# A change to a kernel

A Trainium2 kernel in raw Bass. Each change is traced through the code before it is run; then its result is given, and at the end why.

## The inputs

From the reference program:

~~~python
D_MODEL = 1024
BATCH = 1
SEQ = 256
DEPTH = 4
N_MIXERS = 3
HEAD_DIM = 64
RMS_EPS = 1e-6
NSA_HEADS = 16
NSA_GROUPS = 4
NSA_REP = NSA_HEADS // NSA_GROUPS
NSA_KV = NSA_GROUPS * HEAD_DIM
CMP_BLOCK = 32
CMP_STRIDE = 16
CMP_HIDDEN = 256
SLC_BLOCK = 64
SLC_TOPK = 16
WINDOW = 512
WIN_QBLOCK = 128
NSA_Q_CHUNK = 64
NSA_IN = NSA_HEADS * HEAD_DIM + 6 * NSA_KV + 3 * NSA_HEADS
NSA_SPLITS = [NSA_HEADS * HEAD_DIM + i * NSA_KV for i in range(7)]
MOBA_HEADS = 16
MOBA_BLOCK = 256
MOBA_TOPK = 3
MOBA_Q_CHUNK = 32
CONV_WIDTH = 3
D_FF = -(-8 * D_MODEL // (3 * 256)) * 256
DEPTH_2 = 2
MEM_LEN = 256
N_MIXERS_2 = 2
N_LAYERS_A = (DEPTH_2 + 1) // 2
N_LAYERS_B = DEPTH_2 // 2
MEM_HEADS = 4
MEM_HEAD_DIM = 128
MEM_W = MEM_HEADS * MEM_HEAD_DIM
CHUNK = 128
A_WIDTH = D_MODEL
A_GROUPS = 8
A_GROUP_DIM = A_WIDTH // A_GROUPS
MLA_HEADS = 8
Q_LORA = 512
KV_LORA = 256
NOPE_DIM = 128
ROPE_DIM = 64
V_DIM = 128
QK_DIM = NOPE_DIM + ROPE_DIM
ROPE_BASE = 10000.0
Q_BLOCK = 128
def setup_inputs(seed=0):
    out = dict(first_inputs(seed))
    for name, value in second_inputs(seed + 1).items():
        if name != "x":
            out[name + "_2"] = value
    return out
def setup_inputs(seed=0):
    import zlib
    import numpy as np
    out = dict(_drawn_inputs(seed))
    spreads = {}
    factors = {'mem_norm_g_2': 3.344,
     'mem_qn_g_2': 4.887,
     'mem_kn_g_2': 3.466,
     'a_ln_b_2': 2.711,
     'b_q_norm_g_2': 3.79,
     'b_qn_g_2': 3.256,
     'b_kn_g_2': 5.362,
     'moe_b_group_2': 3.065,
     'moe_b_expert_2': 3.12}
    for name, (base, spread) in spreads.items():
        noise = np.random.default_rng([zlib.crc32(name.encode()), seed]).standard_normal(out[name].shape)
        drawn = base * np.exp(spread * noise) if base else spread * noise
        out[name] = __import__('jax').numpy.asarray(drawn.astype(out[name].dtype))
    for name, factor in factors.items():
        out[name] = (out[name] * factor).astype(out[name].dtype)
    return out
~~~

## The kernel

This version passes the check below. Parts that the changes do not touch are left out, as marked.

~~~python
import math
from contextlib import ExitStack
import concourse.bass as bass
import numpy as np
from concourse import mybir
from concourse.alu_op_type import AluOpType as ALU
F32 = mybir.dt.float32
F32R = mybir.dt.float32r
BF16 = mybir.dt.bfloat16
I32 = mybir.dt.int32
ACT = mybir.ActivationFunctionType
AX = mybir.AxisListType.X
P = 128
T = 2
S = T * P
D = 1024
KD = D // P
PIECE = 2048
RING = 3
LOOKAHEAD = 2
FF = 256
SLOTS = 512
# ... lines 23 to 34 left out
WHOLE = 4
PER_TILE = (N_EXPERT - WHOLE) // 4
G_MIX, G_MEM, G_FFN, G_N1, G_N2 = 0, 32, 40, 72, 88
# ... lines 38 to 42 left out
        self.piece = 0
# ... lines 44 to 61 left out
        self.owed = 0
# ... lines 63 to 76 left out
def build(nc, a, out):
    ctx = ExitStack()
    with ctx:
        def sb(name, shape, dt=F32):
            return ctx.enter_context(nc.sbuf_tensor(name, shape, dt))
        def sem(name):
            return ctx.enter_context(nc.semaphore(name))
        bank = [ctx.enter_context(nc.psum_tensor(f"bank{i}", [P, 512], F32)) for i in range(8)]
        raw = sb("raw", [P, RING, PIECE])
        head = sb("head", [P, RING, PIECE], F32R)
        tail = sb("tail", [P, RING, PIECE], F32R)
# ... lines 88 to 102 left out
        slot_xh = over_tile("slot_xh", [P, 2, KD, P], at_z)
        slot_xl = over_tile("slot_xl", [P, 2, KD, P], at_z + 4 * 2 * D)
        pick = over_tile("pick", [P, T, SLOTS], at_qT)
        pickT = over_tile("pickT", [P, SLOTS // P, S], at_qT + 4 * T * SLOTS)
        row_h = over_tile("row_h", [P, T, KD, P], at_kT)
        row_l = over_tile("row_l", [P, T, KD, P], at_kT + 4 * T * D)
# ... lines 109 to 138 left out
        half = sb("half", [P, 32])
        freq = sb("freq", [P, ROPE // 2])
        rows = z[:, 0, 2 * D:2 * D + 2 * P].rearrange("p (a b) -> p a b", a=2)
# ... lines 142 to 232 left out
        head_made = sem("head_made")
        tail_made = sem("tail_made")
# ... lines 235 to 247 left out
        h_ready = sem("h_ready")
        output_ready = sem("output_ready")
# ... lines 250 to 258 left out
        probT_copied = sem("probT_copied")
        pv_ready = sem("pv_ready")
        o_ready = sem("o_ready")
        dve_step = sem("dve_step")
        act_step = sem("act_step")
        pool_step = sem("pool_step")
        x_loaded = sem("x_loaded")
        mem_loaded = sem("mem_loaded")
        early_rows_loaded = sem("early_rows_loaded")
        rows_loaded = sem("rows_loaded")
        small_loaded = sem("small_loaded")
        wide_loaded = sem("wide_loaded")
        w2_loaded = sem("w2_loaded")
        ws_loaded = sem("ws_loaded")
        stored = sem("stored")
# ... lines 274 to 347 left out
        half_head = sem("half_head")
# ... lines 349 to 352 left out
        y_tail = sem("y_tail")
        block = ctx.enter_context(nc.Block())
        def wait(eng, s, n):
            if not isinstance(n, int) or n > 0:
                eng.wait_ge(s, n)
# ... lines 358 to 486 left out
        def rows_of(x, y, s):
            return (x, y)[s // 2][:, s % 2, :, :].rearrange("p k n -> p (k n)")
# ... lines 489 to 497 left out
        def acc(t, hf):
            return bank[(4, 0)[hf] + t]
# ... lines 500 to 520 left out
        def probT_in(eng, n):
            wait(eng, probT_copied, n + 1)
# ... lines 523 to 603 left out
        width_of = []
# ... lines 605 to 610 left out
        def plan_in(w, k0, K, chunks, dst, gelu=False, back=1, defer=False, between=None, pick=None, at={}):
# ... lines 612 to 636 left out
        def raw_at(n):
            return raw[:, raw_slot[n], :] if raw_slot[n] < RING else raw_extra[raw_slot[n] - RING]
# ... lines 639 to 643 left out
        def _(sp):
            c = Tally()
            def load(n, dsts, srcs):
                wait(sp, tail_made, raw_last[n] + 1)
                for dst, src in zip(dsts, srcs):
                    sp.dma_start(dst, src).then_inc(piece_loaded[raw_slot[n]], 16)
            def gemm_in(w, k0, K, chunks, dst, gelu=False, back=1, defer=False, between=None, pick=None, at={}):
                kp = min(K, 4)
                m = kp // 2
                for c0, width in chunks:
                    for k in range(0, K, kp):
# ... lines 655 to 662 left out
                        else:
                            sp.dma_start(slot[:, 0:2], src[:, 0:2]).then_inc(first_loaded, 16)
# ... lines 665 to 673 left out
            def glu(units, up, down, loaded=None, between=nothing):
                def gate_up_piece(u, k0, slot):
                    to = raw[:, slot, :].rearrange("p (k g n) -> p k g n", k=4, g=2)
                    for w in range(2):
                        sp.dma_start(to[:, :, w, :], up(u, w, k0).rearrange("(k p) n -> p k n", p=P))\
                            .then_inc(piece_loaded[slot], 16)
                def down_piece(u, slot):
                    to = raw[:, slot, :].rearrange("p (k n) -> p k n", k=2)
                    for j in range(2):
                        sp.dma_start(to[:, j, :], down(u, j)).then_inc(piece_loaded[slot], 16)
                n = c.piece
                for i in range(2):
                    sp.wait_ge(tail_made, n + i - RING + 1)
# ... lines 687 to 690 left out
                with sp.Fori(1, units) as u:
                    m = 3 * u + (n - 3)
                    sp.wait_ge(tail_made, m - RING + 1)
                    gate_up_piece(u, 0, n % RING)
                    sp.wait_ge(tail_made, m - RING + 2)
                    gate_up_piece(u, 4, (n + 1) % RING)
                    sp.wait_ge(tail_made, m - RING + 3)
                    down_piece(u - 1, (n + 2) % RING)
                n += 3 * (units - 1)
                sp.wait_ge(tail_made, n - RING + 1)
# ... lines 701 to 703 left out
            def nsa_compress(j):
                if j:
                    sp.wait_ge(cmp_kv, j)
                for k in range(2):
                    for r in range(2):
                        sp.dma_start(w2k[:, k, r, :], a["nsa_cmp_k_w2"][j, k * P:(k + 1) * P, :]).then_inc(w2_loaded, 16)
                    sp.dma_start(w2v[:, k, :], a["nsa_cmp_v_w2"][j, k * P:(k + 1) * P, :]).then_inc(w2_loaded, 16)
                for name in ("nsa_cmp_k_w1", "nsa_cmp_v_w1"):
                    w = a[name][j].rearrange("(j p) n -> p j n", p=P)
                    for b in range(2):
                        slot = raw_at(c.piece).rearrange("p (k n) -> p k n", k=8)
                        load(c.piece, [slot[:, 0:4, :], slot[:, 4:8, :]],
# ... lines 716 to 722 stand in the diff
                                   (G_N2, a["norm2_g_2"], 16), (G_CQ, a["b_q_norm_g_2"], 4),
                                   (G_CQ + 4, a["b_kv_norm_g_2"], 2)):
                    sp.dma_start(g[at:at + n, :], src.rearrange("l (k p) -> (l k) p", p=P)).then_inc(rows_loaded, 16)
                for at, src, n in ((G_MQ, a["mem_qn_g_2"], 2), (G_MK, a["mem_kn_g_2"], 2),
                                   (G_BQ, a["b_qn_g_2"][:, 0:NOPE], 1), (G_BK, a["b_kn_g_2"][:, 0:NOPE], 1),
                                   (G_BS, a["a_b_s_2"][0], 8)):
                    sp.dma_start(g[at:at + n, :], src).then_inc(rows_loaded, 16)
                g = rows[:, 1, :]
                sp.dma_start(g[R_CONV:R_CONV + 24, :], a["conv_w"][0].rearrange("w (k p) -> (w k) p", p=P))\
                    .then_inc(rows_loaded, 16)
                for at, src in ((R_POSK, a["nsa_cmp_pos_k"]), (R_POSV, a["nsa_cmp_pos_v"])):
                    sp.dma_start(g[at:at + 32, :], src.rearrange("l (j i) d -> (l j) (i d)", i=2)).then_inc(rows_loaded, 16)
            def final_norm():
                c.h += 2
            def load_memory():
                sp.wait_ge(o_ready, 80)
                sp.dma_start(mem, a["mem_2"][0].rearrange("(t p) n -> p t n", p=P)).then_inc(mem_loaded, 16)
                sp.dma_start(side[:, 0, 0:D].rearrange("p (g s) -> p g s", g=8),
                             a["a_w_s_2"][0].rearrange("g t s -> t g s")).then_inc(ws_loaded, 16)
                for dst, src in ((final_gain, a["norm_final"].rearrange("(o n) -> o n", o=1)),
                                 (ln_gain, a["a_ln_g_2"]), (ln_bias, a["a_ln_b_2"])):
                    sp.dma_start(dst, src.broadcast_to([P, D])).then_inc(wide_loaded, 16)
            def moe(i):
                expert = {0: 0}
                def gate_up_piece(n, half):
                    to = raw_at(c.piece).rearrange("p (w k n) -> p w k n", w=2, k=4)
                    rows = "(k p) n -> p k n" if n < WHOLE else "(p k) n -> p k n"
                    if n == 1 and not half:
                        wait(sp, tail_made, raw_last[c.piece] + 1)
                        for hf, ready in enumerate((half_loaded, piece_loaded[raw_slot[c.piece]])):
                            for w, name in enumerate(("moe_w_gate_2", "moe_w_up_2")):
                                sp.dma_start(half_of(c.piece, hf)[:, w],
# ... lines 755 to 760 stand in the diff
                    c.piece += 1
                def down_piece(n):
                    to = raw_at(c.piece).rearrange("p (j n) -> p j n", j=2)
# ... lines 764 to 769 left out
                sp.wait_ge(experts_ranked, i + 1)
                for n in range(1, N_EXPERT):
                    expert[n] = sp.value_load(unit_expert[n:n + 1, 0:1], min_val=0, max_val=N_EXPERT - 1)
# ... lines 773 to 776 left out
                down_piece(N_EXPERT - 1)
                c.h += 4
            walk(plan | dict(setup=setup, late_setup=late_setup, load_memory=load_memory, gemm_in=gemm_in, gemm_out=gemm_out, glu=glu, nsa_compress=nsa_compress,
                             nsa=lambda j, w, chunk, dst: gemm_in(w, 0, KD, [chunk], dst),
# ... lines 781 to 789 stand in the diff
            def setup():
                pe.wait_ge(consts_made, 1)
                pe.wait_ge(early_rows_loaded, 16 * 2)
                nc.tensor.transpose(bank[0][:, 0:EARLY], rows[0:EARLY, 0, :], ident[0:EARLY, 0:EARLY]).then_inc(gains_banked, 1)
            def late_setup():
                pe.wait_ge(rows_loaded, 16 * 13)
                nc.tensor.transpose(bank[7][:, 0:124], rows[0:124, 0, :], ident[0:124, 0:124])
                nc.tensor.transpose(bank[7][:, 128:216], rows[0:88, 1, :], ident[0:88, 0:88]).then_inc(gains_banked, 1)
# ... lines 798 to 800 left out
            def four(blocks, m, free):
                for s, v in c.readers[c.at]:
                    pe.wait_ge(s, v)
                for q, b in enumerate(blocks):
# ... lines 805 to 809 left out
            def prep(src, K, gain, source, first=0):
                if source == "mem":
                    pe.wait_ge(mem_loaded, 16)
                elif source == "x":
                    pe.wait_ge(x_loaded, 16)
                elif source == "z":
                    pe.wait_ge(act_z_read, c.act_z)
                    pe.wait_ge(dve_z_read, c.dve_z)
                elif source == "o":
                    pe.wait_ge(o_ready, c.job)
                elif source == "mix":
                    pe.wait_ge(mixed_read, 2)
                if not first:
                    c.split_base = c.split
# ... lines 824 to 829 stand in the diff
                    four([src(t, k) for k in range(k0, k0 + n) for t in range(T)], P, [(split_tail, c.split)])
            def stats(src, width):
                c.norm += 1
            def three(y, x0, x1, cols, start, stop):
                nc.tensor.matmul(y, x0, cols(head), start=start, stop=False)
                nc.tensor.matmul(y, x0, cols(tail), start=False, stop=False)
                return nc.tensor.matmul(y, x1, cols(head), start=False, stop=stop)
# ... lines 837 to 841 left out
            def chunk_piece(k0, K, k, width, rows=range(4), at={}):
                kp = min(K, 4)
                pair = 2 * (c.chunk % 2)
                if c.piece:
                    pe.wait_ge(tail_made, c.piece + 1)
# ... lines 847 to 849 left out
                for kk in rows[0:kp]:
                    if not c.piece and kk == 2:
                        pe.wait_ge(tail_made, 1)
# ... lines 853 to 885 left out
            def out_half(k, t, last, splits, rows=range(2)):
                pe.wait_ge(split_tail, c.split_base + splits)
                pe.wait_ge(tail_made, c.piece + 1)
# ... lines 889 to 896 left out
            def out_of(t, last, splits, units=0):
                def run():
                    if units:
                        pe.wait_ge(prob_ready, 2 * (c.job + units))
                    out_half(0, t, last, splits)
                return run
            def gemm_out(w, K, first=0, between=None, begun=None, tiles=None, at={}):
# ... lines 904 to 909 left out
                for k in range(0 if begun is None else 4, K, 2):
                    pe.wait_ge(split_tail, c.split_base + k // 2 + 1)
                    pe.wait_ge(tail_made, c.piece + 1)
# ... lines 913 to 921 left out
                    for i, (kk, t, hf) in enumerate(order):
# ... lines 923 to 930 left out
                        if final and kk == 1 and i < 7:
                            ins.then_inc(output_ready, 1)
# ... lines 933 to 940 left out
            def glu(units, up, down, loaded=None, between=nothing):
# ... lines 942 to 958 left out
                def down_piece(slot, first, final, beside=None):
# ... lines 960 to 963 left out
                    for i, (j, t, hf) in enumerate(order):
# ... lines 965 to 973 left out
                        if final and j == 1 and i < 7:
                            ins.then_inc(output_ready, 1)
# ... lines 976 to 978 left out
                for i in range(2):
                    pe.wait_ge(tail_made, c.piece + 1)
# ... lines 981 to 983 left out
                def unit(u, first, beside=None):
# ... lines 985 to 987 left out
                    pe.wait_ge(tail_made, n + 1)
                    gate_up_piece(0, base % RING)
                    flip(u + (v0 - 1))
                    pe.wait_ge(tail_made, n + 2)
                    gate_up_piece(4, (base + 1) % RING)
                    pe.wait_ge(gated_tail, 2 * u + 2 * v0)
                    pe.wait_ge(tail_made, n + 3)
# ... lines 995 to 1004 left out
                pe.wait_ge(tail_made, c.piece + 1)
# ... lines 1006 to 1016 left out
            def attend(part, jobs, beside={}):
                flips_copied()
                units = units_of(jobs)
                for i in range(len(units) + 3):
                    if i < len(units):
                        unit, u = units[i], c.job + i
                        s = score_bank(part, u)
                        wait(pe, prob_ready, 2 * (u - 2))
# ... lines 1025 to 1041 left out
                    if i >= 3:
                        unit, u = units[i - 3], c.job + i - 3
                        probT_in(pe, u)
                        wait(pe, o_ready, u)
# ... lines 1046 to 1109 left out
            def nsa(j, w, chunk, dst):
# ... lines 1111 to 1129 left out
                def probsT(t):
                    def run():
                        pe.wait_ge(cmp_probs, j + 1)
                        for g in range(NSA_G):
                            ins = nc.tensor.transpose(bank[3 - t][:, g * P:(g + 1) * P],
                                                      pc[:, t, g, :, :].rearrange("p r c -> p (r c)"), ident[:, :])
                        ins.then_inc(cmp_probsT, 1)
                    return run
                def output(m):
                    def run():
                        t, f = m // 2, m % 2
                        pe.wait_ge(cmp_probsT_copied, T * (j + 1))
                        if m >= 2:
                            pe.wait_ge(cmp_out_copied, 4 * j + m - 1)
                        for g in (2 * f, 2 * f + 1):
                            ins = nc.tensor.matmul(bank[2 + m % 2][:, (g % 2) * 256:(g % 2) * 256 + 256], pcT[:, t, g, :],
                                                   vbd[:, g, :, :].rearrange("p r d -> p (r d)"), start=True, stop=True)
                        ins.then_inc(cmp_out, 1)
# ... lines 1148 to 1215 left out
            def gmlp(w, chunk, dst):
                pe.wait_ge(act_z_read, c.act_z)
                pe.wait_ge(dve_z_read, c.dve_z)
                def rows(k, r0, r1):
# ... lines 1220 to 1275 left out
            def moe(i):
                v0, c0 = c.unit, c.piece
                y0 = 8 * i
# ... lines 1279 to 1315 left out
                def gather(g, k0):
# ... lines 1317 to 1321 left out
                    wait(pe, slot_tails, 2 * KD * i + KD * g + k0)
# ... lines 1323 to 1349 left out
                def gate_up_piece(n, half, beside={}):
                    if n == 1 and not half:
                        pe.wait_ge(half_tail, i + 1)
                    else:
                        pe.wait_ge(tail_made, c.piece + 1)
                    r = c.piece % RING
                    for kk in range(4):
                        k = 4 * half + kk
                        if n == 1 and k == 2:
                            pe.wait_ge(tail_made, c.piece + 1)
# ... lines 1360 to 1377 left out
                def first_down(t, beside=None):
# ... lines 1379 to 1381 left out
                    for j in range(2):
                        if j:
                            pe.wait_ge(tail_made, c.piece + 1)
# ... lines 1385 to 1397 left out
                def first_tiles(beside):
                    pe.wait_ge(tail_made, c.piece + 1)
# ... lines 1400 to 1426 left out
                def down_piece(n, beside=None):
                    pe.wait_ge(gated_tail, 2 * v0 + jobs_before(n + 1))
                    pe.wait_ge(tail_made, c.piece + 1)
# ... lines 1430 to 1433 left out
                    elif n == last_of(1) + 1:
                        pe.wait_ge(y_tail, y0 + 2)
                    elif n == last_of(2) + 1:
                        pe.wait_ge(y_tail, y0 + 4)
# ... lines 1438 to 1440 left out
                    for j in range(2):
                        for s in tiles_of(n):
                            b = spot(n, s)
                            x0, x1 = ah[:, j, b * P:(b + 1) * P], al[:, j, b * P:(b + 1) * P]
                            for hf in range(2):
                                y = bank[2 * (s % 2) + hf][:, :]
                                at = j * D + hf * 512
                                nc.tensor.matmul(y, x0, head[:, r, at:at + 512], start=(n in firsts and j == 0),
                                                 stop=False, skip_group_check=True)
                                nc.tensor.matmul(y, x0, tail[:, r, at:at + 512], start=False, stop=False,
                                                 skip_group_check=True)
                                ins = nc.tensor.matmul(y, x1, head[:, r, at:at + 512], start=False,
                                                       stop=(n in lasts and j == 1), skip_group_check=True)
                        if j == 0 and beside:
                            beside()
                    ins.then_inc(piece_used, 1)
# ... lines 1457 to 1476 stand in the diff
                first_down(0, lambda: flip_of(1))
                spread_bases()
                first_down(1)
                for n in range(1, N_EXPERT):
# ... lines 1481 to 1514 left out
        def _(act):
            c = Tally()
            def make_head(n, width):
                act.wait_ge(piece_loaded[raw_slot[n]], 32 * raw_turn[n])
                wait(act, piece_used, n - RING + 1)
                nc.scalar.activation(head[:, n % RING, 0:width], raw_at(n)[:, 0:width], ACT.Copy).then_inc(head_made, 1)
            def step():
                n = c.piece + LOOKAHEAD
                if n < len(width_of):
                    make_head(n, width_of[n])
                c.piece += 1
            def deferred_step():
                n = c.piece + LOOKAHEAD - c.owed
                make_head(n, width_of[n])
                c.owed -= 1
            def load_table(func):
                nc.scalar.activation(table[:, c.tables:c.tables + 1], half[:, 0:1], func)
                c.tables += 1
# ... lines 1533 to 1540 stand in the diff
                act.wait_ge(gains_ready, 1)
            def late_setup():
                act.wait_ge(gains_banked, 2)
                nc.scalar.activation(gT[:, EARLY:124], bank[7][:, EARLY:124], ACT.Copy)
# ... lines 1545 to 1551 left out
            def prep(src, K, gain, source, first=0):
# ... lines 1553 to 1556 left out
                for k0, n in fills_of(K, gain, first):
# ... lines 1558 to 1572 left out
                    if source == "x" and k0 == 1:
                        act.wait_ge(first_loaded, 16)
                        nc.scalar.activation(head[:, 0, 0:1024], raw[:, 0, 0:1024], ACT.Copy).then_inc(first_head, 1)
                if source == "x":
                    act.wait_ge(piece_loaded[0], 32)
                    nc.scalar.activation(head[:, 0, 1024:2048], raw[:, 0, 1024:2048], ACT.Copy).then_inc(head_made, 1)
                    make_head(1, width_of[1])
            def stats(src, width):
                wait(act, h_ready, c.h)
                for t in range(T):
                    n = T * c.norm + t
                    wait(act, squares, n - 1)
# ... lines 1585 to 1611 left out
            def early_heads(f, b):
                def run():
                    act.wait_ge(fill_ready, c.fill + 1)
                    nc.scalar.activation(xh[:, 2 * f:2 * f + 2, :], bank[b][:, :].rearrange("p (k s) -> p k s", k=2), ACT.Copy)\
                        .then_inc(split_head, 1)
                    c.fill += 1
                    c.split += 1
                return run
# ... lines 1620 to 1629 left out
            def glu(units, up, down, loaded=None, between=nothing):
# ... lines 1631 to 1642 left out
                def head_of(u, m):
                    act.wait_ge(piece_loaded[m % RING], 32 * u + 32 * (m // RING + 1))
                    act.wait_ge(piece_used, 3 * u + (m - RING + 1))
                    nc.scalar.activation(head[:, m % RING, :], raw[:, m % RING, :], ACT.Copy).then_inc(head_made, 1)
# ... lines 1647 to 1664 left out
                unit(units - 1, base + 3 * (units - 1) + 1 < len(width_of))
# ... lines 1666 to 1681 left out
            def attend(part, jobs, beside={}):
                units = units_of(jobs)
                for i in range(len(units) + 3):
                    if i < len(units):
                        unit, u = units[i], c.job + i
                        wait(act, probT_ready, u - 3)
                        for t, ((lo, hi), (at, to)) in enumerate(zip(spans(unit), key_spans(unit))):
                            n = 2 * u + t
                            act.wait_ge(max_ready, 2 * u + 2)
                            if unit[t]["scale"]:
                                act.wait_ge(head_rstd, unit[t]["scale"][2])
                            nc.scalar.activation(probs(u)[:, lo:hi], score_bank(part, u)[:, at:to], ACT.Exp,
# ... lines 1694 to 1707 stand in the diff
            def memory_keys():
                flips([(s, d, m, 1.0) for s, d, m in flips_of_pairs(z, 1536, mkT, 4)])
            def nsa_blocks(j):
                act.wait_ge(gains_ready, 2)
# ... lines 1712 to 1755 left out
            def nsa(j, w, chunk, dst):
# ... lines 1757 to 1762 left out
                def values_out():
                    chunk_out(c.norm - 1, chunk, dst, False)
# ... lines 1765 to 1771 left out
                def probsT(t):
                    def run():
                        act.wait_ge(cmp_probsT, T * j + t + 1)
                        nc.scalar.activation(pcT[:, t, :, :], bank[3 - t][:, :].rearrange("p (g s) -> p g s", g=4), ACT.Copy)\
                            .then_inc(cmp_probsT_copied, 1)
# ... lines 1777 to 1786 left out
            def moba(w, chunk, dst):
                def values_out():
                    chunk_out(c.norm - 1, chunk, dst, False)
# ... lines 1790 to 1820 left out
            def gmlp(w, chunk, dst):
# ... lines 1822 to 1825 left out
                def first_turned():
                    early_heads(0, 3)()
                    load_table(ACT.Gelu)
                def values_out():
                    chunk_out(c.norm - 1, chunk, dst, True)
                    deferred_step()
                attend("gmlp", scores_of_memory(2), {4: first_turned, 5: early_heads(1, 2), 6: values_out})
# ... lines 1833 to 1848 left out
            def mla_queries(f):
# ... lines 1850 to 1855 left out
                for m, (t, n) in enumerate([(t, n) for t in range(T) for n in heads]):
# ... lines 1857 to 1862 left out
                flips(flips_mla()[2])
            def mla(w, chunk, dst, pick):
                c.piece += 1
                c.owed += 1
# ... lines 1867 to 1874 stand in the diff
                v0, c0 = c.unit, c.piece
                n0 = T * (c.norm - 1)
                def slot_heads_of(g, k0):
                    act.wait_ge(slots_gathered, KD * i + KD // 2 * g + k0 // 2 + 1)
                    for k in (k0, k0 + 1):
                        nc.scalar.activation(slots_in(g, k, slot_xh, xh), gather_bank(g, k).rearrange("p (s n) -> p s n", s=2), ACT.Copy,
                                             scale=gN2[:, i, k:k + 1]).then_inc(slot_heads, 1)
                def row_head(t):
                    nc.scalar.activation(row_h[:, t, :, :], h[:, t, :].rearrange("q (p k) -> q k p", k=KD), ACT.Copy)\
# ... lines 1884 to 1934 left out
                nc.scalar.activation(half_in(head, c0 + 3, 0), half_of(c0 + 3, 0), ACT.Copy).then_inc(half_head, 1)
                act.wait_ge(piece_loaded[raw_slot[c0 + 3]], 32 * raw_turn[c0 + 3])
                nc.scalar.activation(half_in(head, c0 + 3, 1), half_of(c0 + 3, 1), ACT.Copy).then_inc(head_made, 1)
# ... lines 1938 to 1944 left out
                for n in range(2, N_EXPERT):
# ... lines 1946 to 1965 left out
                    if c0 + 3 * n + 3 < len(width_of):
                        make_head(c0 + 3 * n + 3, width_of[c0 + 3 * n + 3])
# ... lines 1968 to 1983 left out
        def _(dve):
# ... lines 1985 to 1992 left out
            def make_tail(n, width):
                dve.wait_ge(head_made, n + 1)
                s = n % RING
                nc.vector.tensor_tensor(tail[:, s, 0:width], raw_at(n)[:, 0:width], head[:, s, 0:width].bitcast(F32),
                                        ALU.subtract).then_inc(tail_made, 1)
            def step():
                n = c.piece + LOOKAHEAD
                if n < len(width_of):
                    make_tail(n, width_of[n])
                c.piece += 1
            def deferred_step():
# ... lines 2004 to 2009 stand in the diff
                dve.wait_ge(gains_ready, 2)
            def last_setup(n):
                if n:
                    dve.wait_ge(sines_ready, 1)
# ... lines 2014 to 2016 left out
                    nc.vector.tensor_tensor(wrl, wr[:, :, :, :], wrh.bitcast(F32), ALU.subtract)\
# ... lines 2018 to 2033 left out
                link(nc.vector.tensor_scalar(ang[:, 1, :, :], ang[:, 1, :, :], magic, None, ALU.subtract))
# ... lines 2035 to 2042 left out
            def prep(src, K, gain, source, first=0):
# ... lines 2044 to 2066 left out
                if source == "x":
                    dve.wait_ge(head_made, 1)
                    nc.vector.tensor_tensor(tail[:, 0, 1024:2048], raw[:, 0, 1024:2048], head[:, 0, 1024:2048].bitcast(F32),
                                            ALU.subtract).then_inc(tail_made, 1)
# ... lines 2071 to 2103 left out
            def add_residual():
                for hf in range(2):
                    for t in range(T):
                        if 2 * hf + t < 3:
                            c.outputs += 1
                            dve.wait_ge(output_ready, c.outputs)
# ... lines 2110 to 2112 left out
                        nc.vector.tensor_tensor(x, x, bank[2 * t + hf][:, :], ALU.add).then_inc(h_ready, 1)
                c.h += 4
            def early_tails(f, b):
                def run():
                    dve.wait_ge(split_head, c.split + 1)
                    nc.vector.tensor_tensor(xl[:, 2 * f:2 * f + 2, :], bank[b][:, :].rearrange("p (k s) -> p k s", k=2),
                                            xh[:, 2 * f:2 * f + 2, :].bitcast(F32), ALU.subtract).then_inc(split_tail, 1)
                    c.fill += 1
                    c.split += 1
                return run
# ... lines 2123 to 2130 left out
            def glu(units, up, down, loaded=None, between=nothing):
# ... lines 2132 to 2139 left out
                def gated_tails(v, k0=8):
                    for t in range(T):
                        dve.wait_ge(gated_head, 2 * v + (t + 1))
                        x = xh[:, k0:k0 + 2, t * P:(t + 1) * P].bitcast(F32)
                        nc.vector.tensor_tensor(xl[:, k0:k0 + 2, t * P:(t + 1) * P],
                                                bank[6 + t][:, 0:2 * P].rearrange("p (j s) -> p j s", j=2), x,
                                                ALU.subtract).then_inc(gated_tail, 1)
                def tail_of(u, m):
                    dve.wait_ge(head_made, 3 * u + (m + 1))
                    s = m % RING
                    nc.vector.tensor_tensor(tail[:, s, :], raw[:, s, :], head[:, s, :].bitcast(F32), ALU.subtract)\
                        .then_inc(tail_made, 1)
# ... lines 2152 to 2198 left out
                            count(nc.vector.tensor_copy(cs[:, :, unit[0]["head"], :], score_bank(part, u)[:, 0:2 * w]
                                                        .rearrange("p (t x) -> p t x", t=T)[:, :, 0:NCMP]))
# ... lines 2201 to 2281 left out
            def nsa(j, w, chunk, dst):
                c.piece += 2
                c.owed += 2
                def values_out():
                    chunk_out(c.norm - 1, chunk, dst)
# ... lines 2287 to 2318 left out
                def output(m):
                    def run():
                        t, f = m // 2, m % 2
                        dve.wait_ge(cmp_out, 4 * j + m + 1)
                        dve.wait_ge(o_ready, c.job + output_at[m] - 3)
                        x = o[:, t, 512 * f:512 * (f + 1)]
                        nc.vector.tensor_tensor(x, x, bank[2 + m % 2][:, :], ALU.add).then_inc(cmp_out_copied, 1)
                        dve.wait_ge(cmp_out_copied, 4 * j + m + 1)
# ... lines 2327 to 2341 left out
            def moba(w, chunk, dst):
                def values_out():
                    chunk_out(c.norm - 1, chunk, dst)
# ... lines 2345 to 2366 left out
            def conv(half):
# ... lines 2368 to 2373 left out
                for f in range(2 * half, 2 * half + 2):
# ... lines 2375 to 2377 left out
                    nc.vector.tensor_tensor(xl[:, x:x + 2, :], y, xh[:, x:x + 2, :].bitcast(F32),
                                            ALU.subtract).then_inc(split_tail, 1)
                    c.split += 1
            def final_norm():
                dve.wait_ge(rstd_ready, c.norm)
                dve.wait_ge(wide_loaded, 48)
                for t in range(T):
                    n = T * (c.norm - 1) + t
                    nc.vector.scalar_tensor_tensor(h[:, t, :], h[:, t, :], rstd[:, n:n + 1], final_gain,
                                                   ALU.mult, ALU.mult).then_inc(h_ready, 1)
# ... lines 2388 to 2490 left out
                head_variance(16, 4, QK)
                flips(flips_mla()[2])
            def mla(w, chunk, dst, pick):
                c.piece += 1
# ... lines 2495 to 2502 stand in the diff
                v0, c0 = c.unit, c.piece
                n0 = T * (c.norm - 1)
                b4, b8, b44 = [P, T, N_GROUP], [P, T, PER_GROUP], [P, N_GROUP, N_GROUP]
                hot = rt[:, 2, :, 0:4]
# ... lines 2507 to 2511 left out
                def row_tail(t):
                    dve.wait_ge(row_heads, T * i + t + 1)
                    nc.vector.tensor_tensor(row_l[:, t, :, :], h[:, t, :].rearrange("q (p k) -> q k p", k=KD),
                                            row_h[:, t, :, :].bitcast(F32), ALU.subtract).then_inc(row_tails, 1)
                def choose_group():
# ... lines 2517 to 2524 left out
                    nc.vector.tensor_tensor(rt[:, 0, :, 0:4], G, over(r1[:, 0, :], b4, 2), ALU.subtract)\
# ... lines 2526 to 2626 left out
                def weigh_slots():
# ... lines 2628 to 2633 left out
                    nc.vector.tensor_tensor(cw[:, 1, :, :], cw[:, 1, :, :], cw[:, 0, :, :], ALU.subtract).then_inc(weights_ready, 1)
# ... lines 2635 to 2643 left out
                def down_tail(j):
                    dve.wait_ge(head_made, c0 + 3)
                    r, x = (c0 + 2) % RING, slice(j * D, (j + 1) * D)
                    nc.vector.tensor_tensor(tail[:, r, x], raw_at(c0 + 2)[:, x], head[:, r, x].bitcast(F32), ALU.subtract)\
                        .then_inc(tail_made if j else half_down, 1)
                def last_tail(j):
                    m = c0 + 3 * N_EXPERT - 1
                    dve.wait_ge(head_made, m + 1)
                    r, x = m % RING, slice(j * D, (j + 1) * D)
                    ins = nc.vector.tensor_tensor(tail[:, r, x], raw_at(m)[:, x], head[:, r, x].bitcast(F32), ALU.subtract)
                    if j:
                        ins.then_inc(tail_made, 1)
                def ranked_tail(hf):
                    if hf:
                        dve.wait_ge(head_made, c0 + 4)
                    else:
                        dve.wait_ge(half_head, i + 1)
                    nc.vector.tensor_tensor(half_in(tail, c0 + 3, hf), half_of(c0 + 3, hf), half_in(head, c0 + 3, hf).bitcast(F32),
                                            ALU.subtract).then_inc(tail_made if hf else half_tail, 1)
# ... lines 2663 to 2666 left out
                def first_tail(t):
                    dve.wait_ge(gated_head, 2 * v0 + t + 1)
                    nc.vector.tensor_tensor(al[:, :, t * P:(t + 1) * P], bank[6 - t][:, 0:2 * P].rearrange("p (j s) -> p j s", j=2),
                                            ah[:, :, t * P:(t + 1) * P].bitcast(F32), ALU.subtract).then_inc(gated_tail, 1)
                def slot_tails_of(g, k0):
                    for k in (k0, k0 + 1):
                        dve.wait_ge(slot_heads, 2 * KD * i + gathered(g, k if g else k0 + 1))
                        nc.vector.scalar_tensor_tensor(slots_in(g, k, slot_xl, xl), gather_bank(g, k).rearrange("p (s n) -> p s n", s=2),
                                                       gN2[:, i, k:k + 1], slots_in(g, k, slot_xh, xh).bitcast(F32),
                                                       ALU.mult, ALU.subtract).then_inc(slot_tails, 1)
# ... lines 2677 to 2683 left out
                def gated_tails(n):
                    dve.wait_ge(gated_head, 2 * v0 + jobs_before(n + 1))
                    if n < WHOLE:
                        nc.vector.tensor_tensor(al[:, :, :], bank[6][:, :].rearrange("p (j s) -> p j s", j=2),
                                                ah[:, :, :].bitcast(F32), ALU.subtract).then_inc(gated_tail, 2)
                    else:
                        b = spot(n, 0)
                        x = ah[:, :, b * P:(b + 1) * P].bitcast(F32)
                        nc.vector.tensor_tensor(al[:, :, b * P:(b + 1) * P],
                                                bank[6 + b][:, 0:2 * P].rearrange("p (j s) -> p j s", j=2), x,
                                                ALU.subtract).then_inc(gated_tail, 1)
# ... lines 2695 to 2700 left out
                def y_tails(s):
                    for hf in range(2):
                        dve.wait_ge(y_head, 8 * i + 2 * s + hf + 1)
                        at = slice(hf * 512, (hf + 1) * 512)
                        nc.vector.tensor_tensor(rows_of(slot_xl, row_l, s)[:, at], bank[2 * (s % 2) + hf][:, :],
                                                rows_of(slot_xh, row_h, s)[:, at].bitcast(F32), ALU.subtract).then_inc(y_tail, 1)
# ... lines 2707 to 2955 left out
~~~

## The check

Each version is built for the chip and then run in the instruction-level simulator with its race detector on. The run must end, and the outputs must be finite and agree with the reference within bounds. A version can fail by a data race, a semaphore race, a deadlock, NaN or inf, wrong values, a read of memory that it has not written, or a refusal by the build. The simulator fills memory that was never written with NaN and refuses most reads of bytes that still belong to an earlier tile.

## Change 1, to the kernel above

~~~diff
--- before.py
+++ after.py
@@ -716,7 +716,11 @@
                              [w[:, 8 * b:8 * b + 4, :], w[:, 8 * b + 4:8 * b + 8, :]])
                         c.piece += 1
             def setup():
-                sp.dma_start(h[:, :, :], a["x"][0].rearrange("(t p) n -> p t n", p=P)).then_inc(x_loaded, 16)
+                sp.dma_start(rows[G_MIX:G_MIX + 32, 0, :], a["norm_mix"].rearrange("l (k p) -> (l k) p", p=P))\
+                    .then_inc(early_rows_loaded, 16)
+                x = a["x"][0].rearrange("(t p) n -> p t n", p=P)
+                for hf in range(2):
+                    sp.dma_start(h[:, :, hf * 512:(hf + 1) * 512], x[:, :, hf * 512:(hf + 1) * 512]).then_inc(x_loaded, 16)
             def late_setup():
                 g = rows[:, 0, :]
                 for at, src, n in ((G_FFN, a["norm_ffn"], 32), (G_N1, a["norm1_g_2"], 16),
@@ -755,6 +759,8 @@
                                              a[name][i, expert[n]].rearrange(rows, k=KD)[:, 2 * hf:2 * hf + 2, :]).then_inc(ready, 16)
                         c.piece += 1
                         return
+                    if n == 2 and not half:
+                        sp.wait_ge(half_head, i + 1)
                     load(c.piece, [to[:, w, :, :] for w in range(2)],
                          [a[name][i, expert[n]].rearrange(rows, k=KD)[:, 4 * half:4 * half + 4, :]
                           for name in ("moe_w_gate_2", "moe_w_up_2")])
@@ -781,9 +787,13 @@
                              moba=lambda w, chunk, dst: gemm_in(w, 0, KD, [chunk], dst),
                              gmlp=lambda w, chunk, dst: gemm_in(w, 0, KD, [chunk], dst),
                              mla=lambda w, chunk, dst, pick: gemm_in(w, 8, 2, [chunk], dst, pick=pick), final_norm=final_norm, moe=moe))
-            wait(sp, h_ready, c.h)
-            sp.dma_start(out[0].rearrange("(t p) n -> p t n", p=P), h[:, :, :]).then_inc(stored, 16)
-            sp.wait_ge(stored, 16)
+            out_rows = out[0].rearrange("(t p) n -> p t n", p=P)
+            wait(sp, h_ready, c.h - 2)
+            sp.dma_start(out_rows[:, :, 0:512], h[:, :, 0:512]).then_inc(stored, 16)
+            for t in range(T):
+                wait(sp, h_ready, c.h - 1 + t)
+                sp.dma_start(out_rows[:, t, 512:1024], h[:, t, 512:1024]).then_inc(stored, 16)
+            sp.wait_ge(stored, 16 * 3)
         @block.tensor
         def _(pe):
             c = Tally()
@@ -824,6 +834,8 @@
                     c.single = K == KD and gain is not None
                     c.at = 0
                 for k0, n in fills_of(K, gain, first):
+                    if source == "x" and k0 == 4:
+                        pe.wait_ge(x_loaded, 32)
                     if source == "h":
                         pe.wait_ge(h_ready, c.h - (2 if k0 < 4 and c.halves else 0))
                     c.split += 1
@@ -1457,20 +1469,17 @@
                     c.piece += 1
                 def scatter():
                     pe.wait_ge(y_tail, y0 + 6)
-                    for s in range(3):
-                        for hf in range(2):
+                    for hf in range(2):
+                        for s in range(4):
+                            if s == 3:
+                                pe.wait_ge(y_tail, y0 + 7 + hf)
                             for t in range(T):
                                 for m, (x, y) in enumerate(((slot_xh, row_h), (slot_xl, row_l))):
-                                    nc.tensor.matmul(acc(t, hf)[:, :], pickT[:, s, t * P:(t + 1) * P],
-                                                     rows_of(x, y, s)[:, hf * 512:(hf + 1) * 512],
-                                                     start=(s == 0 and m == 0), stop=False)
-                    for hf in range(2):
-                        pe.wait_ge(y_tail, y0 + 7 + hf)
-                        for t in range(T):
-                            for m, (x, y) in enumerate(((slot_xh, row_h), (slot_xl, row_l))):
-                                ins = nc.tensor.matmul(acc(t, hf)[:, :], pickT[:, 3, t * P:(t + 1) * P],
-                                                       rows_of(x, y, 3)[:, hf * 512:(hf + 1) * 512], start=False, stop=(m == 1))
-                            ins.then_inc(output_ready, 1)
+                                    ins = nc.tensor.matmul(acc(t, hf)[:, :], pickT[:, s, t * P:(t + 1) * P],
+                                                           rows_of(x, y, s)[:, hf * 512:(hf + 1) * 512],
+                                                           start=(s == 0 and m == 0), stop=(s == 3 and m == 1))
+                                if s == 3:
+                                    ins.then_inc(output_ready, 1)
                 logits(0)
                 gate_up_piece(0, 0, {(0, 0): lambda: logits(KD // 2), (1, 0): scores})
                 first_tiles({(0, 1): count_pairs, (0, 2): sum_ranks, (1, 2): lambda: flip_of(0), (1, 3): sum_bases})
@@ -1533,8 +1542,6 @@
             def setup():
                 g = rows[:, 0, :]
                 act.dma_start(g[G_MEM:G_MEM + 8, :], a["mem_norm_g_2"].rearrange("(k p) -> k p", p=P))\
-                    .then_inc(early_rows_loaded, 16)
-                act.dma_start(g[G_MIX:G_MIX + 32, :], a["norm_mix"].rearrange("l (k p) -> (l k) p", p=P))\
                     .then_inc(early_rows_loaded, 16)
                 act.wait_ge(gains_banked, 1)
                 nc.scalar.activation(gT[:, 0:EARLY], bank[0][:, 0:EARLY], ACT.Copy).then_inc(gains_ready, 1)
@@ -1694,14 +1701,14 @@
                                                  scale=scale_of(unit[t], t) if unit[t]["scale"] else 1.0,
                                                  bias=negmax[:, n % 8:n % 8 + 1], accum_out=total[:, n:n + 1])\
                                 .then_inc(prob_ready, 1)
-                    if i in beside:
-                        beside[i]()
                     u = c.job + i - 2
                     if 2 <= i < len(units) + 2:
                         w = spans(units[i - 2])[1][1]
                         act.wait_ge(probT_ready, u + 1)
                         wait(act, pv_ready, u - 1)
                         nc.scalar.activation(probsT_of(u)[:, 0:w], bank[4 + u % 2][:, 0:w], ACT.Copy).then_inc(probT_copied, 1)
+                    if i in beside:
+                        beside[i]()
                 c.job += len(units)
             def norm_memory_keys():
                 pass
@@ -1867,8 +1874,9 @@
                 deferred_step()
                 def values_out():
                     chunk_out(c.norm - 2, chunk, dst, False)
+                values_out()
                 attend("mla", heads_of_mla() + scores_of_memory(4),
-                       {1: values_out, 6: early_heads(0, 0), 8: early_heads(1, 1), 10: early_heads(2, 0), 11: early_heads(3, 1),
+                       {6: early_heads(0, 0), 8: early_heads(1, 1), 10: early_heads(2, 0), 11: early_heads(3, 1),
                         12: deferred_step})
                 step()
             def moe(i):
@@ -2004,6 +2012,16 @@
                 n = c.piece + LOOKAHEAD - c.owed
                 make_tail(n, width_of[n])
                 c.owed -= 1
+            def deferred_quarter(q):
+                def run():
+                    n = c.piece + LOOKAHEAD - c.owed
+                    dve.wait_ge(head_made, n + 1)
+                    x, s = slice(q * width_of[n] // 4, (q + 1) * width_of[n] // 4), n % RING
+                    ins = nc.vector.tensor_tensor(tail[:, s, x], raw_at(n)[:, x], head[:, s, x].bitcast(F32), ALU.subtract)
+                    if q == 3:
+                        ins.then_inc(tail_made, 1)
+                        c.owed -= 1
+                return run
             def setup():
                 dve.wait_ge(gains_ready, 1)
             def late_setup():
@@ -2495,8 +2513,10 @@
                 c.owed += 1
                 def values_out():
                     chunk_out(c.norm - 2, chunk, dst)
+                values_out()
                 attend("mla", heads_of_mla() + scores_of_memory(4),
-                       {0: deferred_step, 1: values_out, 7: early_tails(0, 0), 9: early_tails(1, 1), 11: early_tails(2, 0),
+                       {3: deferred_quarter(0), 4: deferred_quarter(1), 5: deferred_quarter(2), 6: deferred_quarter(3),
+                        7: early_tails(0, 0), 9: early_tails(1, 1), 11: early_tails(2, 0),
                         12: early_tails(3, 1), 13: deferred_step})
                 step()
             def moe(i):
~~~

### Trace

1. Hunks in diff order.
   - SP `setup`: `norm_mix` goes to `rows` on SP (`early_rows_loaded`). `x` goes to `h` in two column halves, each +16 on `x_loaded`.
   - SP `moe`: a wait on `half_head` before piece (2, 0).
   - SP tail: three stores instead of one, with waits `c.h - 2`, `c.h - 1`, `c.h`, and `stored` to 48.
   - PE `prep`: `x_loaded` 32 at `k0 == 4`.
   - PE `scatter`: column half outermost, slots inside, on `acc` banks 4, 5, 0, 1.
   - ACT `setup`: the `norm_mix` DMA is removed.
   - ACT `attend`: `beside` runs after the `probsT` copy.
   - ACT and DVE `mla`: `values_out()` comes before `attend`.
   - DVE: `deferred_quarter` 0 to 3 at trips 3 to 6 replaces `deferred_step` at trip 0.

2. Early rows. The `mem_norm_g_2` DMA on ACT adds 16 and the `norm_mix` DMA on SP adds 16. PE asks `early_rows_loaded, 16 * 2`, the whole sum, so completion order is irrelevant. Rows 0 to 31 and 32 to 39 are disjoint. This closes on the full count.

3. The `x` load. SP issues `h[:, :, 0:512]`, +16, then `h[:, :, 512:1024]`, +16, with no wait between. The maximum is 32. PE runs `elif source == "x": pe.wait_ge(x_loaded, 16)`, transposes blocks from the early columns, and waits for 32 only at `k0 == 4`. Does 16 mean that the first half has landed?
   - The Trainium skill's page "DMA: Bandwidth & Descriptors" says that a DMA's 16 counts come from engines finishing independently. When two DMAs in flight share a semaphore, early completions of the later one can fill the count for the earlier.
   - Each half has 128 partitions outermost, hence up to 16 engines. Engine 0 may post for both halves while engine 15 has posted for neither: 8 engines posting twice give 16.
   - The same page denies that one issuing queue makes completion FIFO, so common issue from SP does not close the question.
   - Before the change there was one DMA and 16 was its full count. Now different sets of increments can meet the wait of 16.

4. Does another line order the halves before PE's first read? PE's setup waits are `consts_made` and `early_rows_loaded`, neither tied to the x DMAs. The `norm_mix` DMA precedes them on SP and says nothing about x. No printed line separates the two increments. Other partial loads use separate names: the first part of piece 0 posts `first_loaded`, and the split expert piece uses `half_loaded` beside `piece_loaded`. Ordinary pieces post twice but are consumed at `32 * raw_turn[n]`, a full count. The new intermediate wait stays open.

5. The wait of 32 at `k0 == 4`: `fills_of` is left out. ACT's test `k0 == 1` shows a finer start for x, and whether 4 is a fill start is not printed. If it is, 32 is a full count and closes the second half. Readers of x in `stats` are partly left out too. The finding of step 3 needs neither.

6. SP `half_head, i + 1`. SP has already issued both halves of piece (1, 0) when it reaches `n == 2`, and also pieces (1, 1) and down 0. ACT's `half_head` increment is on `half_in(head, c0 + 3, 0)`, which comes before it waits for the full `piece_loaded` of that piece. The printed producer needs no expert-2 data, so no cycle appears.

7. Output stores. Are the last two `h_ready` increments whole rows, as in `final_norm`, making `c.h - 2` too early? That function writes `h[:, t, :]`, two increments, and would conflict if it came last. However, its gain is `norm_final`, with no `_2` suffix, and the second model's norms are `norm1_g_2`, `norm2_g_2` and the like. It therefore normalises the first model's result, and the last step is `moe`, with `c.h += 4`. DVE's printed `add_residual` runs `hf` outside `t`, so after the first two of four increments columns 0 to 511 of both tiles are complete, and `c.h - 1`, `c.h` fit tiles 0 and 1 of the upper half. The MoE residual's own lines are left out; the PE signals run hf, then t. `stored` is awaited at 48, its full sum. No fault is shown here.

8. `scatter`. For hf = 0, s = 0..2 write banks 4 and 5 with start only at s = 0, m = 0; s = 3 waits `y0 + 7`, adds 4 matmuls with stop at m = 1, and signals after each t. For hf = 1, banks 0 and 1 start afterwards. These banks held slot tile 2 (`2 * (s % 2) + hf`), and `y0 + 6` says its tails are taken. Tile 3 is in banks 2 and 3. Two signals per half, four in all, in the old order. Each bank sees eight matmuls as before. At s = 3, hf = 0 reads columns 0 to 511 only, whose tail is the seventh. That closes.

9. ACT `attend`. At trip i the copy waits for `probT_ready` u + 1 and `pv_ready` u - 1. These waits now precede the beside work. For `early_heads` at 6, 8, 10, 11 the work is merely later in the same trip. A cycle would need PE to await the fill before transposing unit i - 2; the PE beside schedule is left out, and nothing printed shows one.

10. `values_out()` before `attend`: ACT and DVE read the chunk for `c.norm - 2`, which they read at trip 1 before. The PE body of `mla` is left out, so the chunk's issue place cannot be read.

11. `deferred_quarter`. With width 2048 the slices are 0:512, 512:1024, 1024:1536, 1536:2048, each after `head_made, n + 1`. Until q = 3, `c.owed` and `c.piece` stay fixed, so n is one value. `tail_made` rises once, after the fourth on the in-order DVE queue. All operands are SBUF, of matching width. ACT made that head before `attend`. The deferred step at 13 then takes the next piece, since `owed` fell at trip 6. The count is intact.

12. Weighing. Step 3 stands: `x_loaded >= 16` sits between two concurrent +16 DMAs, on the first prep of the run and on every schedule. Steps 6 to 11 leave only unseen lines. The likely first report is an ambiguous semaphore wait at the start; stale columns of `h` would be its consequence.

Verdict before the run: it fails with a semaphore race (chance of passing: 17 in 100).

### Result

The version failed with a semaphore race.

~~~text
SemaphoreRace: PE (I-2590) waits for semaphore $141 x_loaded >= 16, which can be met by SP (I-67) (incremented it to 16) and also by SP (I-68) (incremented it to 32): on hardware the wait may pass after either.
~~~

## Trying a fix

Step 3 found this fault: I-67 and I-68 are the two column-half loads of `h`, and I-2590 is PE's `x_loaded, 16` in `prep`. The halves need separate counts. A second semaphore keeps both loads in flight and the early start.

~~~diff
--- before.py
+++ after.py
@@ -264,4 +264,5 @@
         pool_step = sem("pool_step")
         x_loaded = sem("x_loaded")
+        x_rest_loaded = sem("x_rest_loaded")
         mem_loaded = sem("mem_loaded")
         early_rows_loaded = sem("early_rows_loaded")
@@ -721,5 +722,6 @@
                 x = a["x"][0].rearrange("(t p) n -> p t n", p=P)
                 for hf in range(2):
-                    sp.dma_start(h[:, :, hf * 512:(hf + 1) * 512], x[:, :, hf * 512:(hf + 1) * 512]).then_inc(x_loaded, 16)
+                    sp.dma_start(h[:, :, hf * 512:(hf + 1) * 512], x[:, :, hf * 512:(hf + 1) * 512])\
+                        .then_inc((x_loaded, x_rest_loaded)[hf], 16)
             def late_setup():
                 g = rows[:, 0, :]
@@ -836,5 +838,5 @@
                 for k0, n in fills_of(K, gain, first):
                     if source == "x" and k0 == 4:
-                        pe.wait_ge(x_loaded, 32)
+                        pe.wait_ge(x_rest_loaded, 16)
                     if source == "h":
                         pe.wait_ge(h_ready, c.h - (2 if k0 < 4 and c.halves else 0))
~~~

Each semaphore now gets one DMA's 16, and each wait asks for that full count, so neither wait is ambiguous. One more semaphore is used, which likely fits. The left-out `fills_of` must start a fill at 4, and a left-out reader of `h` may rest on `x_loaded` alone. The moved `values_out()` and the later `beside` calls could still hide a cycle. These risks look small beside the closed fault. Chance of passing: 83 in 100.

The patched version passed the check.

The pass confirms that giving each half of `h` its own semaphore clears the race, with both loads still in flight and PE's early start kept; the patched version was not run on a chip. It cures the fault, adds no order between the loads, and gives up one more semaphore. The forecast guessed at the left-out `fills_of` and at other readers of `h`; the check found no fault there.

## Why change 1 failed

The deciding rule is in the Trainium skill's page "DMA: Bandwidth & Descriptors": only the full count of a DMA says that its data has landed, and two DMAs in flight on one semaphore can fill each other's count. Before the change one DMA fed the semaphore, so PE's wait asked for its full count.

A chip could be harmed: PE could transpose columns of `h` that have not landed. The page reports stale data observed on trn2 from such sharing; this kernel was not run there.

The trace in hindsight. The trace's forecast of a semaphore race was right, and step 3 decided it, with step 4 excluding another ordering line. Step 12 holds as well: the ambiguity is there on every schedule, while stale columns of `h`, its possible consequence, depend on completion timing.

Steps 5, 7, 9 and 10 rested partly on left-out lines: `fills_of`, the MoE residual, the PE beside schedule and the PE body of `mla`. The patched version keeps those parts of the change, so for the simulator's check their doubts are settled, including the store waits and the moved `values_out()`; nothing is settled for a chip.

To carry over. When several DMAs add to the same semaphore, as after one is split, check every wait for a value below the total: unless each DMA that the wait does not count is ordered after the wait, or after the full counts of those that it counts, a partial value does not say which has landed.
